# A change to a kernel

A Trainium2 kernel in Tile for eight cores. Each change is traced through the code before it is run; then its result is given, and at the end why.

## The inputs

From the reference program:

~~~python
D_MODEL = 1024
BATCH = 1
SEQ = 256
DEPTH = 2
D_PLE = 256
D_POOL = 512
D_CONV = D_MODEL - D_POOL
POOL_WINDOWS = (2, 4, 8, 16)
N_POOL_GROUPS = len(POOL_WINDOWS)
POOL_GROUP_DIM = D_POOL // N_POOL_GROUPS
CONV_WIDTH = 31
D_IN_PROJ = D_POOL + 2 * D_CONV
D_FF_DENSE = 2816
N_EXPERTS = 8
TOP_K = 2
D_FF_EXPERT = 3584
N_DENSE = (DEPTH + 1) // 2
N_MOE = DEPTH // 2
DEEPNORM_ALPHA = (2.0 * DEPTH) ** 0.25
DEEPNORM_BETA = (8.0 * DEPTH) ** -0.25
LN_EPS = 1e-5
kernel_name = "hybrid_pool_conformer_moe_deepnorm"
_drawn_inputs = setup_float32
def setup_float32(seed: int = 0) -> dict:
    key = jax.random.key(0)
    ks = iter(jax.random.split(key, 32))
    f32 = jnp.float32
    def nrm(shape, scale):
        return jax.random.normal(next(ks), shape, f32) * scale
    def gain(shape):
        return 1.0 + nrm(shape, 0.02)
    L = DEPTH
    return {
        "x": nrm((BATCH, SEQ, D_MODEL), 1.0),
        "p": nrm((DEPTH, BATCH, SEQ, D_PLE), 1.0),
        "w_in": nrm((L, D_MODEL, D_IN_PROJ), D_MODEL ** -0.5),
        "pool_w": nrm((L, N_POOL_GROUPS, POOL_GROUP_DIM, POOL_GROUP_DIM), POOL_GROUP_DIM ** -0.5),
        "pool_scale": gain((L, D_POOL)),
        "conv_w": nrm((L, CONV_WIDTH, D_CONV), CONV_WIDTH ** -0.5),
        "conv_b": nrm((L, D_CONV), 0.02),
        "conv_ln_g": gain((L, D_CONV)),
        "conv_ln_b": nrm((L, D_CONV), 0.02),
        "conv_pw": nrm((L, D_CONV, D_CONV), D_CONV ** -0.5),
        "w_out": nrm((L, D_MODEL, D_MODEL), DEEPNORM_BETA * D_MODEL ** -0.5),
        "ln1_g": gain((L, D_MODEL)),
        "ln1_b": nrm((L, D_MODEL), 0.02),
        "dense_w1": nrm((N_DENSE, D_MODEL, D_FF_DENSE), D_MODEL ** -0.5),
        "dense_w3": nrm((N_DENSE, D_MODEL, D_FF_DENSE), D_MODEL ** -0.5),
        "dense_w2": nrm((N_DENSE, D_FF_DENSE, D_MODEL), DEEPNORM_BETA * D_FF_DENSE ** -0.5),
        "router_w": nrm((N_MOE, D_MODEL, N_EXPERTS), D_MODEL ** -0.5),
        "exp_w1": nrm((N_MOE, N_EXPERTS, D_MODEL, D_FF_EXPERT), D_MODEL ** -0.5),
        "exp_w3": nrm((N_MOE, N_EXPERTS, D_MODEL, D_FF_EXPERT), D_MODEL ** -0.5),
        "exp_w2": nrm((N_MOE, N_EXPERTS, D_FF_EXPERT, D_MODEL), DEEPNORM_BETA * D_FF_EXPERT ** -0.5),
        "ln2_g": gain((L, D_MODEL)),
        "ln2_b": nrm((L, D_MODEL), 0.02),
        "ple_gate_w": nrm((L, D_MODEL, D_MODEL), D_MODEL ** -0.5),
        "ple_w": nrm((L, D_PLE, D_MODEL), DEEPNORM_BETA * D_PLE ** -0.5),
    }
def setup_float32(seed=0):
    import zlib
    import numpy as np
    out = dict(_drawn_inputs(seed))
    spreads = {}
    factors = {'pool_scale': 7.327, 'conv_b': 5.899, 'conv_ln_g': 7.109, 'conv_ln_b': 8.0}
    for name, (base, spread) in spreads.items():
        noise = np.random.default_rng([zlib.crc32(name.encode()), seed]).standard_normal(out[name].shape)
        drawn = base * np.exp(spread * noise) if base else spread * noise
        out[name] = __import__('jax').numpy.asarray(drawn.astype(out[name].dtype))
    for name, factor in factors.items():
        out[name] = (out[name] * factor).astype(out[name].dtype)
    return out
def setup_inputs():
    return {k: jnp.asarray(v).astype(jnp.bfloat16) for k, v in setup_float32(0).items()}
~~~

## The kernel

This version passes the check below.

~~~python
import numpy as np
import ml_dtypes
from concourse import mybir
import concourse.bass as bass
ACT = mybir.ActivationFunctionType
OP = mybir.AluOpType
BF = mybir.dt.bfloat16
F32 = mybir.dt.float32
F32R = mybir.dt.float32r
AX = mybir.AxisListType
ALPHA = 4.0 ** 0.25
EPS = 1e-5
G = [list(range(8))]
def input_shard_spec():
    c = ("core_a", "core_b", "hbm")
    return {
        "pool_w": (None, ("core_a", "core_b"), None, "hbm"),
        "pool_scale": (None, c),
        "conv_w": (None, None, c),
        "conv_b": (None, c),
        "dense_w1": (None, None, c),
        "dense_w3": (None, None, c),
        "dense_w2": (None, c, None),
        "exp_w1": (None, c, None, None),
        "exp_w3": (None, c, None, None),
        "exp_w2": (None, c, None, None),
    }
def _consts():
    bf = ml_dtypes.bfloat16
    ident = np.eye(128, dtype=np.float32)
    band = np.zeros((4, 128, 2, 256), np.float32)
    for g, w in enumerate((2, 4, 8, 16)):
        m = np.zeros((256, 256), np.float32)
        for t in range(256):
            lo = max(0, t - w + 1)
            m[lo : t + 1, t] = 1.0 / min(t + 1, w)
            m[t, t] -= 1.0
        band[g] = m.reshape(2, 128, 256).transpose(1, 0, 2)
    tri = np.triu(np.ones((128, 128), np.float32), 1)
    iota = np.broadcast_to(np.arange(256, dtype=np.float32) - 256.0, (128, 256))
    iota8 = np.broadcast_to(np.arange(8, dtype=np.float32), (128, 8))
    misc = np.concatenate([ident, tri, iota, iota8], axis=1).astype(bf)
    return misc, band.astype(bf)
def kernel(tc, ins, outs):
    nc = tc.nc
    misc_np, band_np = _consts()
    misc_d = nc.inline_tensor(misc_np, name="c_misc")
    band_d = nc.inline_tensor(band_np, name="c_band")
    pid = nc.sync.partition_id()
    pidv = nc.vector.partition_id()
    chain = []
    gates = []
    DEPTH = 4
    SY = mybir.DependencyInfo(mybir.DependencyClass.Sync, mybir.DependencyReason.DATA)
    def load(out, in_):
        d = nc.sync.dma_start(out=out, in_=in_)
        chain.append(d)
        return d
    def wload(out, in_):
        d = nc.sync.dma_start(out=out, in_=in_)
        if len(chain) >= DEPTH:
            tc.add_manual_dep(d.ins, chain[-DEPTH].ins.name, SY, reason="pace")
        while gates:
            tc.add_manual_dep(d.ins, gates.pop().ins.name, SY, reason="gate")
        chain.append(d)
        return d
    from contextlib import ExitStack
    with ExitStack() as es:
        cp = es.enter_context(tc.sbuf_pool(name="const", bufs=1))
        wp = es.enter_context(tc.sbuf_pool(name="wts", bufs=1))
        ap = es.enter_context(tc.sbuf_pool(name="act", bufs=1))
        a2 = es.enter_context(tc.sbuf_pool(name="act2", bufs=2))
        xp = es.enter_context(tc.sbuf_pool(name="xch", bufs=4))
        ep = es.enter_context(tc.sbuf_pool(name="exp", bufs=8))
        pp = es.enter_context(tc.psum_pool(name="ps", bufs=4))
        acc_p = es.enter_context(tc.psum_pool(name="psacc", bufs=1))
        es.enter_context(
            tc.manual_schedule(engines={mybir.EngineType.PE, mybir.EngineType.Activation, mybir.EngineType.DVE, mybir.EngineType.SP})
        )
        nc.scalar.preload_act_table(ACT.Silu)
        x_nat = xp.tile([128, 2, 1024], BF, name="x_nat", tag="X")
        xv = ins["x"][0].rearrange("(b p) c -> p b c", p=128)
        misc = cp.tile([128, 520], BF, name="misc")
        nc.scalar.dma_start(out=misc[:], in_=misc_d[:, :])
        for b in range(2):
            load(x_nat[:, b, :], xv[:, b, :])
        ident = misc[:, 0:128]
        tri = misc[:, 128:256]
        iota = misc[:, 256:512]
        iota8 = misc[:, 512:520]
        win, winp = [None] * 2, [None] * 2
        def load_vg(i, f):
            w = wp.tile([128, 8, 128], BF, name="win_vg", tag="win_vg")
            src = ins["w_in"][i].rearrange("(k p) c -> p k c", p=128)
            f(w[:, :, 0:64], src[:, :, bass.ds(pid * 64 + 512, 64)])
            f(w[:, :, 64:128], src[:, :, bass.ds(pid * 64 + 1024, 64)])
            win[i] = w
        def load_wpl(i, f):
            src = ins["w_in"][i].rearrange("(k p) c -> p k c", p=128)
            wpl = wp.tile([128, 8, 128], BF, name="win_p", tag="win_p")
            f(wpl[:], src[:, :, bass.ds((pid // 2) * 128, 128)])
            winp[i] = wpl
        load_vg(0, load)
        load_wpl(0, load)
        cw = cp.tile([31, 2, 64], BF, name="cw")
        nc.scalar.dma_start(out=cw[:], in_=ins["conv_w"].rearrange("i k c -> k i c"))
        band = cp.tile([128, 2, 256], BF, name="band")
        load(band[:], band_d[bass.ds(pid // 2, 1), :, :, :].rearrange("o p b t -> p (o b) t"))
        GBO = cp.tile([2, 2, 128], BF, name="GBO")
        for q, n in enumerate(("ln2_g", "ln2_b")):
            nc.sync.dma_start(out=GBO[q : q + 1], in_=ins[n][:, bass.ds(pid * 128, 128)].unsqueeze(0))
        vecB = cp.tile([36, 128], BF, name="vecB")
        nc.gpsimd.memset(vecB[:], 0.0)
        nc.gpsimd.dma_start(out=vecB[32:34, 0:64], in_=ins["conv_b"][:, :])
        nc.gpsimd.dma_start(out=vecB[34:36, 0:64], in_=ins["pool_scale"][:, :])
        for j, n in enumerate(("conv_ln_g", "conv_ln_b")):
            nc.gpsimd.dma_start(out=vecB[16 * j : 16 * j + 16, 64:128], in_=ins[n].rearrange("i (r c) -> (i r) c", c=64))
        vecA = cp.tile([64, 128], BF, name="vecA")
        for j, n in enumerate(("ln1_g", "ln1_b", "ln2_g", "ln2_b")):
            nc.gpsimd.dma_start(out=vecA[16 * j : 16 * j + 16, :], in_=ins[n].rearrange("i (k c) -> (i k) c", c=128))
        p_nat = cp.tile([128, 2, 2, 256], BF, name="p_nat")
        nc.gpsimd.dma_start(out=p_nat[:], in_=ins["p"][:, 0].rearrange("i (b t) c -> t i b c", t=128))
        rw8 = cp.tile([8, 128, 8], BF, name="rw8")
        nc.gpsimd.dma_start(out=rw8[:], in_=ins["router_w"][0].rearrange("(k p) e -> k p e", p=128))
        plw, WM, WC = [None] * 2, [None] * 2, [None] * 2
        def load_mix(i, rest=True):
            t = a2.tile([128, 64], BF, name="plw", tag="plw")
            wload(t[:], ins["pool_w"][i, 0])
            plw[i] = t
            t = wp.tile([128, 8, 1024], BF, name="WM", tag="WM")
            srcw = ins["w_out"][i, 0:512].rearrange("(r p) c -> p r c", p=64)
            for h in range(2):
                wload(t[0:64, 4 * h : 4 * h + 4], srcw[:, 4 * h : 4 * h + 4])
            WM[i] = t
            if rest:
                load_cpw(i)
            WC[i] = wp.tile([128, 4, 1024], BF, name="WC", tag="WC")
        def load_cpw(i):
            wload(WM[i][64:128, :, 0:512], ins["conv_pw"][i].rearrange("(r p) c -> p r c", p=64))
        def load_wc(i, h):
            srcw = ins["w_out"][i, 512:1024].rearrange("(k p) c -> p k c", p=128)
            wload(WC[i][:, 2 * h : 2 * h + 2], srcw[:, 2 * h : 2 * h + 2])
        load_mix(0)
        DN = wp.tile([128, 8704], BF, name="DN", tag="DN")
        dw1 = DN[:, 0:2816].rearrange("p (k c) -> p k c", k=8)
        dw3 = DN[:, 2816:5632].rearrange("p (k c) -> p k c", k=8)
        dw2 = DN[:, 5632:8704].rearrange("p (k c) -> p k c", k=3)
        def load_dense():
            wload(dw1, ins["dense_w1"][0].rearrange("(k p) c -> p k c", p=128))
            wload(dw3, ins["dense_w3"][0].rearrange("(k p) c -> p k c", p=128))
        def load_dw2a():
            wload(dw2[:, 0:2, :], ins["dense_w2"][0, 0:256].rearrange("(k p) c -> p k c", p=128))
        def load_dw2b():
            wload(dw2[0:96, 2, :], ins["dense_w2"][0, 256:352])
        ple_w = [None] * 2
        def load_ple(i):
            g = wp.tile([128, 8, 128], BF, name="gw", tag="gw")
            w = wp.tile([128, 2, 128], BF, name="pw", tag="pw")
            wload(g[:], ins["ple_gate_w"][i].rearrange("(k p) c -> p k c", p=128)[:, :, bass.ds(pid * 128, 128)])
            wload(w[:], ins["ple_w"][i].rearrange("(k p) c -> p k c", p=128)[:, :, bass.ds(pid * 128, 128)])
            ple_w[i] = g, w
        ew = []
        pieces = [(c, j) for c in range(14) for j in range(3)]
        def load_pieces(n):
            for _ in range(n):
                c, j = pieces.pop(0)
                if j == 0:
                    ew.append((
                        ep.tile([128, 8, 256], BF, name="ew1", tag="ew1"),
                        ep.tile([128, 8, 256], BF, name="ew3", tag="ew3"),
                        ep.tile([128, 2, 1024], BF, name="ew2", tag="ew2"),
                    ))
                t = ew[c][j]
                if j < 2:
                    src = ins[("exp_w1", "exp_w3")[j]][0, 0, :, c * 256 : (c + 1) * 256].rearrange("(k p) f -> p k f", p=128)
                else:
                    src = ins["exp_w2"][0, 0, c * 256 : (c + 1) * 256, :].rearrange("(k p) f -> p k f", p=128)
                wload(t[:], src)
        onesb = cp.tile([128, 128], BF, name="onesb")
        nc.vector.memset(onesb[:], 1.0)
        ones512 = cp.tile([128, 128], BF, name="ones512")
        nc.vector.memset(ones512[:], 1.0 / 512)
        ones1024 = cp.tile([128, 128], BF, name="ones1024")
        nc.vector.memset(ones1024[:], 1.0 / 1024)
        po = [[acc_p.tile([128, 512], F32, name=f"po{jb}{q}") for q in range(2)] for jb in range(2)]
        def warm(n):
            for _ in range(n):
                nc.tensor.matmul(
                    po[0][0][:].rearrange("p (a f) -> p a f", a=4), onesb[:], onesb[:].unsqueeze(1).to_broadcast([128, 4, 128]),
                    start=True, stop=True,
                )
        warm(6)
        sls = []
        for q in range(3):
            t = cp.tile([128, 256], F32, name=f"esl{q}")
            nc.gpsimd.memset(t[:], 0.0)
            sls.append(t)
        I2 = cp.tile([128, 64], BF, name="I2")
        nc.vector.tensor_add(I2[:], ident[:, 0:64], ident[:, 64:128])
        wT = cp.tile([128, 2, 16], BF, name="wT")
        nc.vector.memset(wT[:], 0.0)
        D = []
        def build_D(i, eng):
            d = cp.tile([128, 16, 64], BF, name=f"D{i}")
            eng.tensor_tensor(
                d[:],
                I2[:].unsqueeze(1).to_broadcast([128, 16, 64]),
                wT[:, i, :].unsqueeze(2).to_broadcast([128, 16, 64]),
                OP.mult,
            )
            D.append(d)
        X = xp.tile([128, 8, 256], BF, name="X0", tag="X")
        for q in range(4):
            pt = pp.tile([128, 2, 256], BF, name="pt", tag="mm")
            for b in range(2):
                for k2 in range(2):
                    k = q * 2 + k2
                    nc.tensor.transpose(pt[:, k2, b * 128 : (b + 1) * 128], x_nat[:, b, k * 128 : (k + 1) * 128], ident)
            if q % 2 == 0:
                nc.vector.tensor_copy(X[:, 2 * q : 2 * q + 2, :], pt[:])
            else:
                nc.scalar.copy(X[:, 2 * q : 2 * q + 2, :], pt[:])
        pt = pp.tile([64, 2, 32], BF, name="ptc", tag="mm")
        for i in range(2):
            nc.tensor.transpose(pt[:, i, 0:31], cw[:, i, :], ident[0:31, 0:31])
        nc.scalar.mul(wT[0:64, :, :], pt[:].rearrange("p i (k o) -> p i k o", o=2)[:, :, :, 0], 0.5)
        nc.scalar.mul(wT[64:128, :, 0:15], pt[:, :, 0:30].rearrange("p i (k o) -> p i k o", o=2)[:, :, :, 1], 0.5)
        build_D(0, nc.vector)
        VA = cp.tile([128, 64], F32, name="VA")
        VB = cp.tile([128, 36], F32, name="VB")
        VAb = cp.tile([128, 64], BF, name="VAb")
        m01 = cp.tile([128, 2], F32, name="m01")
        pT = []
        rwf = cp.tile([128, 8, 8], F32, name="rwf")
        def params_b():
            pt = pp.tile([128, 36], BF, name="ptv", tag="mm")
            nc.tensor.transpose(pt[:], vecB[:], ident[0:36, 0:36])
            nc.vector.tensor_copy(VB[:], pt[:])
        def params_a():
            pt = pp.tile([128, 64], BF, name="ptv", tag="mm")
            nc.tensor.transpose(pt[:], vecA[:], ident[0:64, 0:64])
            nc.vector.tensor_copy(VA[:], pt[:])
            nc.vector.tensor_copy(VAb[:], pt[:])
            nc.vector.tensor_copy(m01[:], ident[:, 0:2])
            own_tokens(X, xf0)
            load_wc(0, 0)
            load_wc(0, 1)
            load_dense()
        def params():
            for i in range(2):
                pt = pp.tile([128, 2, 256], BF, name="ptp", tag="mm")
                for k in range(2):
                    for b in range(2):
                        nc.tensor.transpose(pt[:, k, b * 128 : (b + 1) * 128], p_nat[:, i, b, k * 128 : (k + 1) * 128], ident)
                t = cp.tile([128, 2, 256], BF, name=f"pT{i}")
                nc.scalar.mul(t[:], pt[:], 0.5)
                pT.append(t)
            pt = pp.tile([128, 8, 8], BF, name="ptr", tag="mm")
            for e in range(8):
                nc.tensor.transpose(pt[:, e, :], rw8[:, :, e], ident[0:8, 0:8])
            nc.vector.tensor_copy(rwf[:].rearrange("p k e -> p e k"), pt[:])
            build_D(1, nc.gpsimd)
            for q in range(2):
                nc.vector.memset(po[1][q][:], 0.0)
        def coll(out, in_, **kw):
            with tc.collective(replica_groups=G, shared_outs=[out], sems=1) as cc:
                (recv,) = cc.sems
                inc = cc.remote_dma_broadcast_einops(out, in_, remote_sem=recv, **kw)
                cc.wait_inc(recv, inc, acquire=[out])
        def coll_tok(out, in_):
            with tc.collective(replica_groups=G, shared_outs=[out], sems=1) as cc:
                (recv,) = cc.sems
                inc = 0
                for b in range(2):
                    inc += cc.remote_dma_broadcast_einops(
                        out[:, b], in_[16 * b : 16 * b + 16], remote_sem=recv, repeat="R j f -> S (R j) f"
                    )
                cc.wait_inc(recv, inc, acquire=[out])
        def own_tokens(X, dst):
            v = X[:].rearrange("p k (b r j) -> p k b r j", b=2, r=8)
            dv = dst[:].rearrange("p k (b j) -> p k b j", b=2)
            for b in range(2):
                nc.vector.tensor_copy(dv[:, :, b, :], v[:, :, b, bass.ds(pidv, 1), :].rearrange("p k o j -> p k (o j)"))
        def ln_tail(sl, z, T, g, b, outs_):
            n_ = sl.stop - sl.start
            bt = lambda a: a.unsqueeze(1).to_broadcast([n_, 8, 32])
            bc = lambda a: a.unsqueeze(2).to_broadcast([n_, 8, 32])
            mm = ap.tile([128, 32], F32, name="mm", tag="mm")[sl]
            nc.vector.tensor_copy(mm, T[:, 0, :])
            ve = ap.tile([128, 32], F32, name="ve", tag="ve")[sl]
            nc.vector.tensor_mul(ve, mm, mm)
            nc.vector.scalar_tensor_tensor(ve, T[:, 1, :], EPS, ve, OP.add, OP.subtract)
            nc.vector.tensor_scalar(ve, ve, EPS, None, OP.max)
            sd = ap.tile([128, 32], F32, name="sd", tag="sd")[sl]
            nc.scalar.activation(sd, ve, ACT.Sqrt)
            nc.scalar.preload_act_table(ACT.Silu)
            nz = ap.tile([128, 8, 32], F32, name="nz", tag="nz")[sl]
            nc.vector.tensor_sub(nz, z, bt(mm))
            nc.vector.tensor_mul(nz, nz, bc(g))
            rs = ap.tile([128, 32], F32, name="rs", tag="rs")[sl]
            nc.vector.reciprocal(rs, sd)
            nc.vector.tensor_mul(nz, nz, bt(rs))
            return [nc.vector.tensor_add(o, nz, bc(b)) for o in outs_][0]
        bt = lambda a: a.unsqueeze(1).to_broadcast([128, 8, 32])
        bc = lambda a: a.unsqueeze(2).to_broadcast([128, 8, 32])
        def resid_z(xf, pm, jn, i):
            c0 = jn * 32 + i * 8
            z = ap.tile([128, 8, 32], F32, name="z", tag="z")
            nc.vector.scalar_tensor_tensor(z[:], xf, ALPHA, pm, OP.mult, OP.add)
            sq = ap.tile([128, 8, 32], BF, name="sq", tag="sq")
            nc.scalar.activation(sq[:], z[:], ACT.Square)
            zg = a2.tile([128, 8, 32], BF, name="zgb", tag="xb")
            zi = nc.vector.tensor_mul(zg[:], z[:], bc(VA[:, c0 : c0 + 8]))
            zb = ap.tile([128, 8, 32], BF, name="zb", tag="zb")
            nc.vector.tensor_copy(zb[:], z[:])
            T = pp.tile([128, 2, 32], F32, name="T", tag="mm")
            for r in range(8):
                nc.tensor.matmul(T[:, 1, :], ones1024[:], sq[:, r, :], start=(r == 0), stop=False, skip_group_check=True)
            for r in range(8):
                nc.tensor.matmul(T[:, 0, :], ones1024[:], zb[:, r, :], start=False, stop=(r == 7), skip_group_check=True)
            ST = a2.tile([128, 48], F32, name="ST", tag="ST")
            nm = ap.tile([128, 32], F32, name="nm", tag="mm")
            nc.vector.tensor_scalar(nm[:], T[:, 0, :], -1.0, None, OP.mult)
            ve = ap.tile([128, 32], F32, name="ve", tag="ve")
            nc.vector.tensor_mul(ve[:], nm[:], nm[:])
            nc.vector.scalar_tensor_tensor(ve[:], T[:, 1, :], EPS, ve[:], OP.add, OP.subtract)
            nc.vector.tensor_scalar(ve[:], ve[:], EPS, None, OP.max)
            sd = ap.tile([128, 32], F32, name="sd", tag="sd")
            nc.scalar.activation(sd[:], ve[:], ACT.Sqrt)
            nc.scalar.preload_act_table(ACT.Silu)
            cb0 = ap.tile([128, 32], F32, name="cb0", tag="cb0")
            nc.vector.tensor_scalar(cb0[:], nm[:], m01[:, 0:1], None, OP.mult)
            nc.vector.reciprocal(ST[:, 0:32], sd[:])
            si = nc.vector.scalar_tensor_tensor(ST[:, 32:48].bitcast(BF), sd[:], m01[:, 1:2], cb0[:], OP.mult, OP.add)
            return z, zg, ST, nm, zi, si
        def coll2(o1, i1, o2, i2):
            with tc.collective(replica_groups=G, shared_outs=[o1, o2], sems=2) as cc:
                s1, s2 = cc.sems
                n1 = cc.remote_dma_broadcast_einops(o1, i1, remote_sem=s1, repeat="R p f -> S p R f")
                n2 = cc.remote_dma_broadcast_einops(o2, i2, remote_sem=s2, repeat="R p f -> S p R f")
                cc.wait_inc(s1, n1, acquire=[o1])
                cc.wait_inc(s2, n2, acquire=[o2])
        def send_z(zg, ST, name):
            Z = xp.tile([128, 8, 8, 32], BF, name=name, tag="X")
            S = ap.tile([128, 8, 48], F32, name="STr", tag="STr")
            coll2(Z[:].rearrange("p r k t -> p r (k t)"), zg[:].rearrange("p k t -> p (k t)"), S[:], ST[:])
            return Z, S
        def gb_rows(dst, w, c0, n):
            pr_ = pp.tile([2, n], F32, name="gbr", tag="mm")
            for k in range(8):
                nc.tensor.matmul(pr_[:], VAb[:, c0 + k : c0 + k + 17 : 16], w[:, k, :], start=(k == 0), stop=(k == 7))
            nc.vector.tensor_copy(dst, pr_[:])
        def mixer(i, xk, n4, xo, post, post2):
            pvg = pp.tile([128, 256], F32, name="pvg", tag="mm")
            for k in range(8):
                nc.tensor.matmul(n4(pvg[:]), win[i][:, k, :], xk(k), start=(k == 0), stop=(k == 7))
            sg = ap.tile([64, 256], F32, name="sg", tag="sg")
            nc.scalar.activation(sg[:], pvg[64:128, :], ACT.Tanh, scale=0.5)
            V2 = ap.tile([128, 288], BF, name="V2", tag="V2")
            nc.gpsimd.memset(V2[:, 0:30], 0.0)
            nc.gpsimd.memset(V2[64:128, 284:288], 0.0)
            nc.gpsimd.memset(V2[0:64, 284:288], 0.0)
            nc.vector.scalar_tensor_tensor(V2[0:64, 30:286], sg[:], 1.0, pvg[0:64, :], OP.add, OP.mult)
            nc.vector.tensor_copy(V2[64:128, 29:285], V2[0:64, 30:286])
            pu = pp.tile([128, 256], F32, name="pu", tag="mm")
            for k in range(8):
                nc.tensor.matmul(n4(pu[:]), winp[i][:, k, :], xk(k), start=(k == 0), stop=(k == 7))
            u = ap.tile([128, 256], BF, name="u", tag="u")
            nc.scalar.copy(u[:], pu[:])
            py = pp.tile([64, 256], F32, name="py", tag="mm")
            for k in range(8):
                nc.tensor.matmul(py[:], D[i][:, k, :], V2[:, 2 * k : 2 * k + 256], start=(k == 0), stop=False)
            post()
            pd = pp.tile([128, 2, 64], F32, name="pd", tag="mm")
            for b in range(2):
                nc.tensor.matmul(pd[:, b, :], u[:, b * 128 : (b + 1) * 128], plw[i][:], start=(b == 0), stop=(b == 1), skip_group_check=True)
            for k in range(8, 16):
                nc.tensor.matmul(py[:], D[i][:, k, :], V2[:, 2 * k : 2 * k + 256], start=False, stop=(k == 15))
            d = ap.tile([128, 2, 64], BF, name="d", tag="d")
            nc.vector.tensor_copy(d[:], pd[:])
            ym = ap.tile([128, 8, 32], BF, name="ym", tag="ym")
            perm = lambda a: a.rearrange("p s (b j) -> p b s j", b=2)
            nat = lambda a: a.rearrange("p (b s j) -> p b s j", b=2, s=8)
            nc.scalar.activation(perm(ym[64:128]), nat(py[:]), ACT.Identity, bias=VB[0:64, 32 + i : 33 + i])
            nc.scalar.preload_act_table(ACT.Sqrt)
            ppo = pp.tile([64, 256], F32, name="ppo", tag="mm")
            for b in range(2):
                nc.tensor.matmul(ppo[:], d[:, b, :], band[:, b, :], start=(b == 0), stop=(b == 1))
            gates.append(nc.vector.tensor_scalar(perm(ym[0:64]), nat(ppo[:]), VB[0:64, 34 + i : 35 + i], None, OP.mult))
            YA = a2.tile([128, 8, 32], BF, name="YA", tag="YA")
            coll(YA[:], ym[:], rearrange="R p S t -> S p R t")
            post2()
            warm(4)
            yc = YA[64:128]
            sq = ap.tile([128, 8, 32], BF, name="sqc", tag="sq")
            nc.scalar.activation(sq[64:128], yc, ACT.Square)
            T = pp.tile([128, 2, 32], F32, name="Tc", tag="mm")
            for r in range(8):
                nc.tensor.matmul(T[:, 0, :], ones512[64:128], YA[64:128, r, :], start=(r == 0), stop=False, skip_group_check=True)
            for r in range(8):
                nc.tensor.matmul(T[:, 1, :], ones512[64:128], sq[64:128, r, :], start=False, stop=(r == 7), skip_group_check=True)
            pm = pp.tile([128, 8, 32], F32, name="pm", tag="mm")
            for m in range(8):
                for r in range(8):
                    nc.tensor.matmul(
                        pm[:, m, :], WM[i][0:64, r, m * 128 : (m + 1) * 128], YA[0:64, r, :],
                        start=(m == 0 and r == 0), stop=False, skip_group_check=True,
                    )
            warm(3)
            sn = ap.tile([128, 8, 32], F32, name="sn", tag="sn")
            ln_tail(slice(64, 128), yc, T[64:128], VB[64:128, i * 8 : i * 8 + 8], VB[64:128, 16 + i * 8 : 24 + i * 8], [sn[64:128]])
            s = ap.tile([128, 8, 32], BF, name="s", tag="s")
            nc.scalar.activation(s[64:128], sn[64:128], ACT.Silu)
            nc.scalar.preload_act_table(ACT.Sqrt)
            pc = pp.tile([128, 4, 32], F32, name="pc", tag="mm")
            for m in range(4):
                for r in range(8):
                    nc.tensor.matmul(
                        pc[:, m, :], WM[i][64:128, r, m * 128 : (m + 1) * 128], s[64:128, r, :],
                        start=(m == 0 and r == 0), stop=(m == 3 and r == 7), skip_group_check=True,
                    )
            yv = ap.tile([128, 4, 32], BF, name="yv", tag="yv")
            nc.vector.tensor_copy(yv[:], pc[:])
            for m in range(8):
                for k in range(4):
                    nc.tensor.matmul(
                        pm[:, m, :], WC[i][:, k, m * 128 : (m + 1) * 128], yv[:, k, :],
                        start=False, stop=(m == 7 and k == 3), skip_group_check=True,
                    )
            return pm
        def resid_ln(xf, pm, jn, i, f32_first=False, gate=False, f32=True):
            zb = ap.tile([128, 8, 32], BF, name="zb", tag="zb")
            nc.vector.scalar_tensor_tensor(zb[:], xf, ALPHA, pm, OP.mult, OP.add)
            sq = ap.tile([128, 8, 32], BF, name="sq", tag="sq")
            nc.scalar.activation(sq[:], zb[:], ACT.Square)
            z = ap.tile([128, 8, 32], F32, name="z", tag="z")
            nc.vector.scalar_tensor_tensor(z[:], xf, ALPHA, pm, OP.mult, OP.add)
            T = pp.tile([128, 2, 32], F32, name="T", tag="mm")
            for r in range(8):
                nc.tensor.matmul(T[:, 0, :], ones1024[:], zb[:, r, :], start=(r == 0), stop=False, skip_group_check=True)
            for r in range(8):
                nc.tensor.matmul(T[:, 1, :], ones1024[:], sq[:, r, :], start=False, stop=(r == 7), skip_group_check=True)
            warm(5)
            xo = ap.tile([128, 8, 32], F32, name="xn", tag="xn")
            c0 = jn * 32 + i * 8
            xb = a2.tile([128, 8, 32], BF, name="xb", tag="xb")
            o = [xo[:]] if f32_first else [xb[:], xo[:]] if f32 else [xb[:]]
            first = ln_tail(slice(0, 128), z[:], T[:], VA[:, c0 : c0 + 8], VA[:, c0 + 16 : c0 + 24], o)
            if gate:
                gates.append(first)
            if f32_first:
                nc.scalar.copy(xb[:], xo[:])
            return xo, xb
        def reduce_scatter(pf_bf, mid):
            rc = xp.tile([128, 8, 256], BF, name="rc", tag="X")
            nc.scalar.preload_act_table(ACT.Sqrt)
            coll(rc[:], pf_bf[:], rearrange="R p S t -> S p R t")
            mid()
            warm(4)
            ps = pp.tile([128, 256], F32, name="rs_ps", tag="mm")
            for r in range(8):
                nc.tensor.matmul(ps[:], ident, rc[:, r, :], start=(r == 0), stop=(r == 7))
            return ps[:].rearrange("p (m t) -> p m t", m=8)
        xf0 = ap.tile([128, 8, 32], F32, name="xo", tag="xo")
        pm = mixer(0, lambda k: X[:, k, :], lambda a: a, xf0, params_b, params_a)
        z1, zg1, ST1, nm1, zi, si = resid_z(xf0[:], pm[:], 0, 0)
        gates.append(zi)
        load_dw2a()
        gates.append(si)
        load_dw2b()
        load_ple(0)
        load_vg(1, wload)
        load_wpl(1, wload)
        load_mix(1, rest=False)
        X1, S1 = send_z(zg1, ST1, "X1")
        x1 = ap.tile([128, 8, 32], F32, name="xn", tag="xn")
        nc.vector.tensor_add(x1[:], z1[:], bt(nm1[:]))
        nc.vector.tensor_mul(x1[:], x1[:], bc(VA[:, 0:8]))
        nc.vector.tensor_mul(x1[:], x1[:], bt(ST1[:, 0:32]))
        nc.vector.tensor_add(x1[:], x1[:], bc(VA[:, 16:24]))
        wr = cp.tile([2, 2, 352], BF, name="wr")
        gb_rows(wr[:, 0, :], dw1, 0, 352)
        gb_rows(wr[:, 1, :], dw3, 0, 352)
        warm(3)
        h = ap.tile([128, 3, 256], BF, name="h", tag="hd")
        r8 = lambda a: a.rearrange("p (r t) -> p r t", r=8)
        h13s = []
        for m in range(3):
            mm = 128 if m < 2 else 96
            h13 = pp.tile([128, 2, 256], F32, name="h13", tag="mm")
            for j, w in enumerate((dw1, dw3)):
                for k in range(8):
                    nc.tensor.matmul(
                        r8(h13[0:mm, j, :]), w[:, k, m * 128 : m * 128 + mm], X1[:, :, k, :],
                        start=(j == 0 and k == 0), stop=False, skip_group_check=True,
                    )
            h13s.append(h13)
        for m in range(3):
            mm = 128 if m < 2 else 96
            for j in range(2):
                nc.tensor.matmul(
                    r8(h13s[m][0:mm, j, :]), wr[:, j, m * 128 : m * 128 + mm], S1[0:2, :, 32:48].bitcast(BF),
                    start=False, stop=True, skip_group_check=True,
                )
            rsx = S1[0:mm, :, 0:32]
            a1 = ap.tile([128, 256], F32, name="a1", tag=("P", "Pg")[m % 2])
            nc.vector.tensor_mul(r8(a1[0:mm]), r8(h13s[m][0:mm, 0, :]), rsx)
            sl = a2.tile([128, 256], F32, name="sl", tag="sl")
            nc.scalar.activation(sl[0:mm], a1[0:mm], ACT.Silu)
            a3 = ap.tile([128, 256], F32, name="a3", tag=("Sm", "t2")[m % 2])
            nc.vector.tensor_mul(r8(a3[0:mm]), r8(h13s[m][0:mm, 1, :]), rsx)
            (nc.vector if m == 2 else nc.gpsimd).tensor_mul(h[0:mm, m, :], sl[0:mm], a3[0:mm])
        params()
        def evac_pf(pf, pa, c2):
            o = pf[:].rearrange("p s (m t) -> p m s t", m=8)[:, 2 * c2 : 2 * c2 + 2]
            src = pa[:].rearrange("p j (s t) -> p j s t", s=8)
            if c2 % 2 == 0:
                return nc.vector.tensor_copy(o, src)
            return nc.scalar.copy(o, src)
        pf = xp.tile([128, 8, 256], BF, name="pf", tag="X")
        for c2 in range(4):
            pa = pp.tile([128, 2, 256], F32, name="pa", tag="mm")
            for j in range(2):
                c = c2 * 2 + j
                for m in range(3):
                    mm = 128 if m < 2 else 96
                    nc.tensor.matmul(pa[:, j, :], dw2[0:mm, m, c * 128 : (c + 1) * 128], h[0:mm, m, :], start=(m == 0), stop=(m == 2))
            last = evac_pf(pf, pa, c2)
        gates.append(last)
        load_cpw(1)
        OD = wp.tile([128, 8704], BF, name="OD", tag="DN")
        O = [OD[:, 0:1024], OD[:, 1024:2048]]
        nc.gpsimd.memset(O[1], 0.0)
        NB = 8
        pqs = []
        wg2 = cp.tile([2, 2, 128], BF, name="wg2")
        def ple_pre(i):
            pq = pp.tile([128, 256], F32, name="pq", tag="mm")
            for k in range(2):
                nc.tensor.matmul(pq[:], ple_w[i][1][:, k, :], pT[i][:, k, :], start=(k == 0), stop=(k == 1))
            t = ap.tile([128, 256], F32, name="pqs", tag="pqs")
            nc.vector.tensor_copy(t[:], pq[:])
            pqs.append(t)
            gb_rows(wg2[:, i, :], ple_w[i][0], 32 + i * 8, 128)
        def ple(i, zg, ST):
            Y2, S2 = send_z(zg, ST, "Y2")
            warm(4)
            Y2v = Y2[:].rearrange("p r k (b j) -> p k b r j", b=2)
            S2v = S2[:, :, 0:32].rearrange("p r (b j) -> p b r j", b=2)
            S2c = S2[0:2, :, 32:48].bitcast(BF).rearrange("p r (b j) -> p b r j", b=2)
            pg = pp.tile([128, 2, 256], F32, name="pg", tag="mm")
            for k in range(8):
                nc.tensor.matmul(n4(pg[:, 0, :]), ple_w[i][0][:, k, :], Y2v[:, k], start=(k == 0), stop=False, skip_group_check=True)
            warm(4)
            nc.tensor.matmul(n4(pg[:, 0, :]), wg2[:, i, :], S2c, start=False, stop=False, skip_group_check=True)
            nc.tensor.matmul(n4(pg[:, 1, :]), GBO[:, i, :], S2c, start=False, stop=True, skip_group_check=True)
            zo = ap.tile([128, 256], F32, name="zo", tag="sn")
            for b in range(2):
                nc.vector.tensor_copy(
                    n4(zo[:])[:, b], Y2v[:, bass.ds(pidv, 1), b].rearrange("p o r j -> p (o r) j")
                )
            ga_ = ap.tile([128, 256], F32, name="ga_", tag="tg1")
            nc.vector.tensor_mul(n4(ga_[:]), n4(pg[:, 0, :]), S2v)
            tg = ap.tile([128, 256], F32, name="tg", tag="nz")
            nc.scalar.activation(tg[:], ga_[:], ACT.Tanh, scale=0.5)
            nc.vector.tensor_add(zo[:], pg[:, 1, :], zo[:])
            nc.vector.tensor_mul(n4(zo[:]), n4(zo[:]), S2v)
            t2 = ap.tile([128, 256], F32, name="t2", tag="t2")
            nc.vector.scalar_tensor_tensor(t2[:], tg[:], 1.0, pqs[i][:], OP.add, OP.mult)
            y3b = ap.tile([128, 256], BF, name="y3b", tag="x3b")
            gates.append(nc.vector.tensor_add(y3b[:], zo[:], t2[:]))
            return y3b
        n4 = lambda a: a.rearrange("p (b r j) -> p b r j", b=2, r=8)
        ps = reduce_scatter(pf, lambda: ple_pre(0))
        _, zg2, ST2, _, zi, si = resid_z(x1[:], ps, 1, 0)
        gates.append(zi)
        load_wc(1, 0)
        gates.append(si)
        load_wc(1, 1)
        load_pieces(1)
        x3b = ple(0, zg2, ST2)
        X3 = xp.tile([128, 8, 256], BF, name="X3", tag="X")
        coll(X3[:], x3b[:], repeat="R p f -> S p R f")
        load_pieces(3)
        warm(5)
        x3 = ap.tile([128, 8, 32], F32, name="x3", tag="xo")
        def fill1():
            own_tokens(X3, x3)
            load_pieces(8)
            load_ple(1)
        pm = mixer(1, lambda k: X3[:, k, :], lambda a: a, x3, lambda: None, fill1)
        y1, y1b = resid_ln(x3[:], pm[:], 0, 1, f32_first=True)
        pl = pp.tile([32, 8], F32, name="pl", tag="mm")
        for k in range(8):
            nc.tensor.matmul(pl[:], y1[:, k, :], rwf[:, k, :], start=(k == 0), stop=(k == 7))
        yt = ap.tile([32, 8, 128], BF, name="yt", tag="yt")
        ptys = []
        for hh_ in range(2):
            pty = pp.tile([32, 4, 128], BF, name="pty", tag="mm")
            for k in range(4):
                nc.tensor.transpose(pty[:, k, :], y1b[:, 4 * hh_ + k, :], ident)
            ptys.append(pty)
        nc.scalar.copy(yt[:, 0:4], ptys[0][:])
        L = ap.tile([32, 8], F32, name="L", tag="L")
        nc.vector.tensor_copy(L[:], pl[:])
        m8 = ap.tile([32, 8], F32, name="m8", tag="m8")
        i8 = ap.tile([32, 8], mybir.dt.uint32, name="i8", tag="i8")
        nc.vector.max(m8[:], L[:])
        dm = ap.tile([32, 1], F32, name="dm", tag="dm")
        nc.vector.tensor_sub(dm[:], m8[:, 0:1], m8[:, 1:2])
        nc.vector.max_index(i8[:], m8[:], L[:])
        i8f = ap.tile([32, 8], F32, name="i8f", tag="i8f")
        nc.vector.tensor_copy(i8f[:], i8[:])
        th = ap.tile([32, 1], F32, name="th", tag="th")
        nc.scalar.activation(th[:], dm[:], ACT.Tanh, scale=0.5)
        nc.scalar.copy(yt[:, 4:8], ptys[1][:])
        w12 = ap.tile([32, 2], F32, name="w12", tag="w12")
        nc.vector.tensor_scalar(w12[:, 0:1], th[:], 0.5, 0.5, OP.mult, OP.add)
        nc.vector.tensor_scalar(w12[:, 1:2], th[:], -0.5, 0.5, OP.mult, OP.add)
        ga = ap.tile([32, 8], F32, name="ga", tag="ga")
        gb = ap.tile([32, 8], F32, name="gb", tag="gb")
        nc.vector.tensor_scalar(ga[:], iota8[0:32], i8f[:, 0:1], w12[:, 0:1], OP.is_equal, OP.mult)
        nc.vector.tensor_scalar(gb[:], iota8[0:32], i8f[:, 1:2], w12[:, 1:2], OP.is_equal, OP.mult)
        gates.append(nc.vector.tensor_add(ga[:], ga[:], gb[:]))
        load_pieces(12)
        GA = ap.tile([128, 2, 8], F32, name="GA", tag="GA")
        XT = xp.tile([128, 2, 1024], BF, name="XT", tag="X")
        ytf = yt[:].rearrange("p k c -> p (k c)")
        with tc.collective(replica_groups=G, shared_outs=[XT[:], GA[:]], sems=2) as cc:
            sx, sg = cc.sems
            ix = ig = 0
            for b in range(2):
                ix += cc.remote_dma_broadcast_einops(XT[:, b], ytf[16 * b : 16 * b + 16], remote_sem=sx, repeat="R j f -> S (R j) f")
            for b in range(2):
                ig += cc.remote_dma_broadcast_einops(GA[:, b], ga[16 * b : 16 * b + 16], remote_sem=sg, repeat="R j f -> S (R j) f")
            cc.wait_inc(sg, ig, acquire=[GA[:]])
            cc.wait_inc(sx, ix, acquire=[XT[:]])
        warm(4)
        hps = []
        for q in range(3):
            t = pp.tile([128, 2, 256], F32, name="eh13", tag="mm")
            nc.scalar.activation(t[:, 1, :], iota, ACT.Copy, scale=0.0)
            hps.append(t)
        gap_ = GA[:, :, bass.ds(pidv, 1)].rearrange("p b o -> p (b o)")
        mkb = ap.tile([128, 2], BF, name="mkb", tag="mkb")
        nc.vector.tensor_scalar(mkb[:], gap_, 0.0, None, OP.is_gt)
        gate = ap.tile([128, 2], F32, name="gate", tag="gate")
        nc.vector.tensor_copy(gate[:], gap_)
        pr = pp.tile([128, 4], F32, name="pr", tag="mm")
        nc.tensor.matmul(pr[:, 2:3], onesb[:], mkb[:, 0:1], start=True, stop=False, skip_group_check=True)
        nc.tensor.matmul(pr[:, 2:3], onesb[:], mkb[:, 1:2], start=False, stop=False, skip_group_check=True)
        nc.tensor.matmul(pr[:, 0:1], tri, mkb[:, 0:1], start=False, stop=False, skip_group_check=True)
        nc.tensor.matmul(pr[:, 1:2], onesb[:], mkb[:, 0:1], start=False, stop=False, skip_group_check=True)
        nc.tensor.matmul(pr[:, 1:2], tri, mkb[:, 1:2], start=False, stop=True, skip_group_check=True)
        cnt = ap.tile([1, 2], mybir.dt.int32, name="cnt", tag="cnt")
        nc.vector.tensor_scalar(cnt[:, 0:1], pr[0:1, 2:3], 1.0, None, OP.max)
        nc.vector.tensor_scalar(cnt[:, 1:2], pr[0:1, 2:3], 128.0, 511.0, OP.is_gt, OP.mult)
        rk = ap.tile([128, 2], F32, name="rk", tag="rk")
        nc.vector.scalar_tensor_tensor(rk[:], mkb[:], -256.0, pr[:, 0:2], OP.mult, OP.add)
        P = ap.tile([128, 2, 256], BF, name="P", tag="P")
        Pg = ap.tile([128, 2, 256], BF, name="Pg", tag="Pg")
        for b in range(2):
            nc.vector.tensor_scalar(P[:, b, :], iota, rk[:, b : b + 1], None, OP.is_equal)
        dyn = {}
        for en, eng in (("pe", nc.tensor), ("act", nc.scalar), ("dve", nc.vector)):
            rn = eng.value_load(cnt[0:1, 0:1], min_val=1, max_val=256)
            rb = eng.value_load(cnt[0:1, 1:2], min_val=0, max_val=511)
            regs = [eng.shape_register(q) for q in range(3)]
            if en == "pe":
                eng.move_shape(regs, [[(1, rn)], [(1, rb + 1)], [(1, (rb + 1) // 2 + 1 - (rb + 1) // 512)]])
            else:
                eng.move_shape(regs, [[(1, rn)], [(1, rn), (256, 2)], [(1, rb + 1)]])
            dyn[en] = regs
        dy = lambda a, en, j=0: a.shape_from_register(dyn[en][j])
        for b in range(2):
            nc.gpsimd.tensor_scalar(Pg[:, b, :], iota, rk[:, b : b + 1], gate[:, b : b + 1], OP.is_equal, OP.mult)
        XG = xp.tile([128, 8, 256], BF, name="XG", tag="X")
        for kp in range(4):
            if kp < 2:
                pa = po[0][kp][:].rearrange("p (j t) -> p j t", j=2)
            else:
                pa = pp.tile([128, 2, 256], F32, name="pxg", tag="mm")[:]
            for j in range(2):
                k = kp * 2 + j
                for b in range(2):
                    nc.tensor.matmul(dy(pa[:, j, :], "pe"), XT[:, b, k * 128 : (k + 1) * 128], dy(P[:, b, :], "pe"), start=(b == 0), stop=(b == 1))
            if kp % 2 == 1:
                nc.vector.tensor_copy(dy(XG[:, 2 * kp : 2 * kp + 2, :], "dve", 1), dy(pa, "dve", 1))
            else:
                nc.scalar.activation(dy(XG[:, 2 * kp : 2 * kp + 2, :], "act", 1), dy(pa, "act", 1), ACT.Copy)
        NF = 28
        def up(f):
            a, b3, _ = ew[f // 2]
            h13 = hps[f % 3]
            ff = f % 2
            for j, w in enumerate((a, b3)):
                for k in range(8):
                    nc.tensor.matmul(dy(h13[:, j, :], "pe"), w[:, k, ff * 128 : (ff + 1) * 128], dy(XG[:, k, :], "pe"), start=(k == 0), stop=(k == 7))
            sl = sls[f % 3]
            nc.scalar.activation(dy(sl[:], "act"), dy(h13[:, 0, :], "act"), ACT.Silu)
            hh = a2.tile([128, 256], BF, name="ehh", tag="ehh")
            nc.vector.tensor_mul(hh[:], sl[:], h13[:, 1, :])
            return hh
        def down(f, hh):
            e2 = ew[f // 2][2]
            ff = f % 2
            for q in range(2):
                nc.tensor.matmul(
                    po[0][q][:], hh[:, 0:128], e2[:, ff, q * 512 : (q + 1) * 512],
                    start=(f == 0), stop=(f == NF - 1), skip_group_check=True,
                )
            for q in range(2):
                nc.tensor.matmul(
                    dy(po[1][q][:], "pe", 1), hh[:, 128:256], dy(e2[:, ff, q * 512 : (q + 1) * 512], "pe", 1),
                    start=(f == 0), stop=(f == NF - 1), skip_group_check=True,
                )
        prev = None
        for f in range(NF):
            hh = up(f)
            if prev is not None:
                down(f - 1, prev)
                if f % 2 == 0 and (f - 1) // 2 + NB < 14:
                    load_pieces(3)
            prev = hh
            if f == 3:
                ptS = pp.tile([128, 2, 256], BF, name="ptS", tag="mm")
                for jb in range(2):
                    for b in range(2):
                        nc.tensor.transpose(ptS[:, jb, b * 128 : (b + 1) * 128], Pg[:, b, jb * 128 : (jb + 1) * 128], ident)
                Sm = ap.tile([128, 2, 256], BF, name="Sm", tag="Sm")
                for jb in range(2):
                    nc.scalar.copy(
                        Sm[:, jb].rearrange("p (s b j) -> p b s j", s=8, b=2), ptS[:, jb].rearrange("p (b s j) -> p b s j", s=8, b=2)
                    )
        down(NF - 1, prev)
        nc.vector.tensor_copy(O[0][:, 0:512], po[0][0][:])
        nc.scalar.copy(O[0][:, 512:1024], po[0][1][:])
        nc.vector.tensor_copy(dy(O[1][:, 0:512], "dve", 2), dy(po[1][0][:], "dve", 2))
        nc.scalar.activation(dy(O[1][:, 512:1024], "act", 2), dy(po[1][1][:], "act", 2), ACT.Copy)
        pf = xp.tile([128, 8, 256], BF, name="pf2", tag="X")
        for c2 in range(4):
            pa = pp.tile([128, 2, 256], F32, name="pa2", tag="mm")
            for j in range(2):
                c = c2 * 2 + j
                nc.tensor.matmul(pa[:, j, :], O[0][:, c * 128 : (c + 1) * 128], Sm[:, 0, :], start=True, stop=False)
                nc.tensor.matmul(dy(pa[:, j, :], "pe", 2), O[1][:, c * 128 : (c + 1) * 128], dy(Sm[:, 1, :], "pe", 2), start=False, stop=True)
            evac_pf(pf, pa, c2)
        ps = reduce_scatter(pf, lambda: ple_pre(1))
        _, zg4, ST4, _, _, _ = resid_z(y1[:], ps, 1, 1)
        y3b = ple(1, zg4, ST4)
        ot = ap.tile([128, 2, 128], BF, name="ot", tag="yt")
        for b in range(2):
            pt = pp.tile([128, 128], BF, name="ptf", tag="mm")
            nc.tensor.transpose(pt[:], y3b[:, b * 128 : (b + 1) * 128], ident)
            (nc.vector.tensor_copy, nc.scalar.copy)[b](ot[:, b, :], pt[:])
        OUTt = xp.tile([128, 2, 8, 128], BF, name="OUT", tag="X")
        coll(OUTt[:], ot[:], repeat="R p b f -> S p b R f")
        OUT = OUTt[:].rearrange("p b r f -> p b (r f)")
        ov = outs[0][0].rearrange("(b p) c -> p b c", p=128)
        nc.sync.dma_start(out=ov[:, 0, :], in_=OUT[:, 0])
        nc.scalar.dma_start(out=ov[:, 1, :], in_=OUT[:, 1])
~~~

## The check

Each version is built for the chip and then run in the instruction-level simulator with its race detector on. The run must end, and the outputs must be finite and agree with the reference within bounds. A version can fail by a data race, a semaphore race, a deadlock, NaN or inf, wrong values, a read of memory that it has not written, or a refusal by the build. The simulator fills memory that was never written with NaN and refuses most reads of bytes that still belong to an earlier tile. Tile gives a tile its slot at its first write; tiles of one tag take their slots in the order in which the code first writes them, while other ready work may be reordered; a deadlock over slots is found when the kernel is built.

## Change 1, to the kernel above

~~~diff
--- before.py
+++ after.py
@@ -478,15 +478,26 @@
         nc.vector.tensor_mul(x1[:], x1[:], bc(VA[:, 0:8]))
         nc.vector.tensor_mul(x1[:], x1[:], bt(ST1[:, 0:32]))
         nc.vector.tensor_add(x1[:], x1[:], bc(VA[:, 16:24]))
-        wr = cp.tile([2, 2, 352], BF, name="wr")
-        gb_rows(wr[:, 0, :], dw1, 0, 352)
-        gb_rows(wr[:, 1, :], dw3, 0, 352)
-        warm(3)
+        MM = (128, 128, 96)
+        rowc = pp.tile([128, 6, 2], F32, name="rowc", tag="mm")
+        for j, w in enumerate((dw1, dw3)):
+            for m in range(3):
+                for k in range(8):
+                    nc.tensor.matmul(
+                        rowc[0 : MM[m], 2 * m + j, :], w[:, k, m * 128 : m * 128 + MM[m]], VAb[:, k : k + 17 : 16],
+                        start=(j == 0 and m == 0 and k == 0), stop=(j == 1 and m == 2 and k == 7), skip_group_check=True,
+                    )
+            if j == 0:
+                warm(3)
+        rowb = cp.tile([128, 6, 2], BF, name="rowb")
+        nc.scalar.copy(rowb[:, 0:4], rowc[:, 0:4])
+        nc.scalar.copy(rowb[0:96, 4:6], rowc[0:96, 4:6])
+        wr = cp.tile([2, 6, 128], BF, name="wr")
         h = ap.tile([128, 3, 256], BF, name="h", tag="hd")
         r8 = lambda a: a.rearrange("p (r t) -> p r t", r=8)
         h13s = []
-        for m in range(3):
-            mm = 128 if m < 2 else 96
+        def d_up(m):
+            mm = MM[m]
             h13 = pp.tile([128, 2, 256], F32, name="h13", tag="mm")
             for j, w in enumerate((dw1, dw3)):
                 for k in range(8):
@@ -495,11 +506,11 @@
                         start=(j == 0 and k == 0), stop=False, skip_group_check=True,
                     )
             h13s.append(h13)
-        for m in range(3):
-            mm = 128 if m < 2 else 96
+        def d_fix(m):
+            mm = MM[m]
             for j in range(2):
                 nc.tensor.matmul(
-                    r8(h13s[m][0:mm, j, :]), wr[:, j, m * 128 : m * 128 + mm], S1[0:2, :, 32:48].bitcast(BF),
+                    r8(h13s[m][0:mm, j, :]), wr[:, 2 * m + j, 0:mm], S1[0:2, :, 32:48].bitcast(BF),
                     start=False, stop=True, skip_group_check=True,
                 )
             rsx = S1[0:mm, :, 0:32]
@@ -509,8 +520,24 @@
             nc.scalar.activation(sl[0:mm], a1[0:mm], ACT.Silu)
             a3 = ap.tile([128, 256], F32, name="a3", tag=("Sm", "t2")[m % 2])
             nc.vector.tensor_mul(r8(a3[0:mm]), r8(h13s[m][0:mm, 1, :]), rsx)
-            (nc.vector if m == 2 else nc.gpsimd).tensor_mul(h[0:mm, m, :], sl[0:mm], a3[0:mm])
-        params()
+            return sl, a3
+        def d_h(m, sl, a3):
+            nc.vector.tensor_mul(h[0 : MM[m], m, :], sl[0 : MM[m]], a3[0 : MM[m]])
+        d_up(0)
+        ptw = pp.tile([2, 6, 128], BF, name="ptw", tag="mm")
+        for q in range(6):
+            nc.tensor.transpose(ptw[:, q, 0 : MM[q // 2]], rowb[0 : MM[q // 2], q, :], ident[0 : MM[q // 2], 0 : MM[q // 2]])
+        nc.scalar.copy(wr[:, 0:4, :], ptw[:, 0:4, :])
+        nc.scalar.copy(wr[:, 4:6, 0:96], ptw[:, 4:6, 0:96])
+        d_up(1)
+        f0 = d_fix(0)
+        d_up(2)
+        f1 = d_fix(1)
+        d_h(0, *f0)
+        d_h(1, *f1)
+        f2 = d_fix(2)
+        warm(1)
+        d_h(2, *f2)
         def evac_pf(pf, pa, c2):
             o = pf[:].rearrange("p s (m t) -> p m s t", m=8)[:, 2 * c2 : 2 * c2 + 2]
             src = pa[:].rearrange("p j (s t) -> p j s t", s=8)
@@ -571,7 +598,7 @@
             gates.append(nc.vector.tensor_add(y3b[:], zo[:], t2[:]))
             return y3b
         n4 = lambda a: a.rearrange("p (b r j) -> p b r j", b=2, r=8)
-        ps = reduce_scatter(pf, lambda: ple_pre(0))
+        ps = reduce_scatter(pf, lambda: (params(), ple_pre(0)))
         _, zg2, ST2, _, zi, si = resid_z(x1[:], ps, 1, 0)
         gates.append(zi)
         load_wc(1, 0)
~~~

### Trace

1. The hunks in order.
 - Hunk 1 drops the two `gb_rows` calls for `wr`. It adds PSUM tile `rowc` [128,6,2] (tag `mm`), const tile `rowb` [128,6,2] and a reshaped `wr` [2,6,128], and turns the up-loop into `d_up`.
 - Hunk 2 turns the fix-loop into `d_fix`, indexing `wr[:, 2 * m + j, 0:mm]`.
 - Hunk 3 moves the `h` product to VectorE in `d_h`, adds PSUM tile `ptw` [2,6,128] BF (tag `mm`), interleaves the calls and removes `params()`.
 - Hunk 4 calls `params()` in the `mid` of the first `reduce_scatter`, before `ple_pre(0)`.

2. `rowc` accumulation. `start` is true only at j=0, m=0, k=0. That write covers 128 partitions and columns 0:2. By the Trainium skill's PSUM page, it clears the has_written bits of the whole 2 KiB bank on all four quadrants.
 - First trips: m=0, k=0 overwrites columns 0:2, and k=1..7 add.
 - Middle trip: j=0, m=1, k=0 goes to `2 * m + j` = 2, whose bits are clear, so it overwrites; k=1 adds.
 - Last trip: j=1, m=2 goes to slot 5 on partitions 0:96, overwriting at k=0 and adding to k=7, where `stop` is set.
 Does `warm(3)` between j=0 and j=1 clear those bits? It writes `po[0][0]`, a separate bank. The sums survive.

3. Operands and values of `rowc`. The stationary is `w[:, k, m*128 : m*128+MM[m]]`, with columns 0:128, 128:256 and 256:352, inside 352. The moving operand is `VAb[:, k : k + 17 : 16]`, columns k and k+16. `vecA` rows are 16*j + 8*i + k, so these are `ln1_g` and `ln1_b` of layer 0, the pair that `gb_rows(…, 0, 352)` took. `VAb` is written in `params_a`, called as `post2` of the first mixer, before this point. The result is the transpose of the former rows.

4. `rowb` reads. `rowb[:, 0:4]` takes slots 0 to 3, all 128 partitions written; `rowb[0:96, 4:6]` takes slots 4 and 5 on the 96 written partitions. Are partitions 96:128 of slots 4 and 5 read later? The transposes use `rowb[0 : MM[q // 2], q, :]`; q=4,5 gives 96. Unwritten bytes stay unread.

5. `ptw`. Each transpose takes [MM,2] with identity [MM,MM] to [2,MM]. Slot q starts at byte 256·q; 128 or 96 elements is even and contiguous, so every pair is an aligned word as the PSUM page demands for 2-byte transposes. The tile is 1536 bytes, within one bank. Each transpose may clear bits in that bank, but nothing accumulates there, and the data stays. The ACT copies read slots 0:4 in full and 4:6 in columns 0:96, exactly what was written. All six transposes and both copies touch one bank from two engines; the tile dependency puts the copies after the transposes.

6. `wr` use. q = 2m+j matches `wr[:, 2 * m + j, 0:mm]`. Row 0 is the gain sum, meeting S1 row 0, which is −mean (`m01[:, 0:1]` picks partition 0); row 1 is the bias sum, meeting the deviation on partition 1. Rounding to bf16 occurs once, in `rowb`, and the transpose only moves it. Same values as before, apart from accumulation detail.

7. Slots of `mm` (four banks; `po` holds the other four). First writes run T, rowc, h13₀, ptw, h13₁, h13₂, pa₀. Say T=s0, rowc=s1, h13₀=s2, ptw=s3. Then h13₁ needs T free: its VectorE reads in `resid_z` come earlier. h13₂ needs rowc free: the two ACT copies precede. pa₀ needs ptw or h13₀ free: their readers are the two ACT `wr` copies and the `a1` and `a3` products of `d_fix(0)`, all emitted before pa₀. Does PE wait on ACT while ACT waits on PE? ACT's `wr` copies need `ptw`, which PE issues after `d_up(0)` and before `d_fix(0)`. The chain only points backwards in every queue: no cycle.

8. Open groups in `h13`. h13₀ stays open across ptw and h13₁, each in its own bank. `d_fix(0)` adds onto columns whose bits are set. `d_fix(2)` covers 96 partitions, the quadrants its own start cleared and wrote. This closes.

9. SBUF reuse. `a1` tags are P, Pg, P; `a3` tags Sm, t2, Sm; `sl` has two slots. Trip m=2 needs P from a1₀ (read by silu₀), sl's first slot and Sm, both read by `d_h(0)`. VectorE order is fix0, fix1, d_h(0), d_h(1), fix2, d_h(2), so the releasing read precedes the reusing write. Had `d_h(0)` come after fix2, a3₂ would wait for ever; it does not. `d_h` inputs both start at partition 0, so the two-SBUF-input quadrant rule is met.

10. SBUF space. The sum is near the limit, so in bytes, small tiles rounded up to 32: exp 98304, wts 48640, xch 16384, const 20384, act 22688, act2 5760: 212160. `wr` grows 1408 to 1536 and `rowb` adds 24, rounded to 32: 212320, against about 208 KiB. It fits, by about 500 bytes.

11. Moved `params()`. It writes `pT`, `rwf`, `D[1]` and `po[1]`. First readers: `ple_pre(0)` uses `pT[0]`, and the lambda's tuple evaluates `params()` first; `D[1]` is read in mixer 1; `rwf` at the router; `po[1]` in `down`. Nothing read them between the old and new places; `warm` uses only `po[0][0]`. `D.append` still follows `D[0]`.

12. Slots and queues there. ptp, ptp, ptr, pq, gbr, rs_ps follow pa₃, each evacuated on ACT or VectorE before the fourth-next is needed. `build_D(1, nc.gpsimd)` now follows the `O[1]` memset on GpSimd, which waits only for the last dense readers of the DN slot; it needs only I2 and `wT`. Could GpSimd block the exchange? None of its inputs comes from `rc`, so no circular wait forms. The ACT work is scalings, which need no table beyond the one active.

13. Weighing. Nothing found leads to a failure. The riskiest new access is the shared-bank accumulation in `rowc` with a single `start`; the whole-bank, all-quadrant clear by the first 128-partition write closes it. Second is the reuse of `sl` and Sm, closed by `d_h(0)` before `d_fix(2)`. The narrow SBUF margin leaves residual doubt. The forecast is a pass.

Verdict before the run: it passes the check (chance of passing: 90 in 100).

### Result

The version passed the check.

## Why change 1 passed

A near version read memory that it had not written, or went out of bounds:

~~~text
concourse.bass_interp.WorkerFailure: Worker process crashed during simulation: 1 (exit code 1), 2 (exit code 1), 3 (exit code 1), 4 (exit code 1), 5 (exit code 1), 6 (exit code 1), 7 (exit code 1), 8 (exit code 1)
Worker 1 raised RuntimeError: Attempt to read data for psum tensor rowc_553 (id: 21) accessed memory that's potentially conflicting with
- Tc_312 (line 397, id: 17)
(The other workers' errors are in this exception's `raised`, and on stderr.)
~~~

From that version to this one:

~~~diff
--- before.py
+++ after.py
@@ -491,5 +491,6 @@
                 warm(3)
         rowb = cp.tile([128, 6, 2], BF, name="rowb")
-        nc.scalar.copy(rowb[:], rowc[:])
+        nc.scalar.copy(rowb[:, 0:4], rowc[:, 0:4])
+        nc.scalar.copy(rowb[0:96, 4:6], rowc[0:96, 4:6])
         wr = cp.tile([2, 6, 128], BF, name="wr")
         h = ap.tile([128, 3, 256], BF, name="h", tag="hd")
~~~

It holds because `rowb` takes from `rowc` only what matmuls wrote. `rowc` is [128,6,2], but at m=2 the output is `rowc[0 : MM[m], 2 * m + j, :]` with `MM[2]` = 96. Partitions 96 to 127 of slots 4 and 5 are never written. The two copies `rowb[:, 0:4]` and `rowb[0:96, 4:6]` leave that corner out, and the transposes for q = 4 and 5 take 96 partitions, so nothing reads it later.

The near version copied `rowb[:], rowc[:]` and was refused with "potentially conflicting with - Tc_312". With `bufs=4`, tag `mm` is first written in the order Tc, pm, pc, T, rowc, and by the message `rowc` gets Tc's slot. Slots 4 and 5 are bytes 32 to 47 of each partition, and Tc's 256 bytes cover them. On partitions 96 to 127 they still belonged to Tc. The message names the pair; the exact bytes follow from the code.

The deciding rule is the check's: most reads of bytes that still belong to an earlier tile are refused, this ACT copy's among them. In the near version the stale values would have gone only to a part of `rowb` that no transpose reads, so by the code its results would not change; not run on a chip.

The trace in hindsight. Step 4 decided it: slots 4 and 5 are copied only on the 96 written partitions, and the transposes read no more. It did not name the tile whose bytes lie there, which the message gives as Tc. Step 13 ranked the `rowc` accumulation as riskiest, while the near run broke at the copy of step 4.

Step 12's order of `build_D` after the `O[1]` memset rests on a guess, since Pool is not among the `manual_schedule` engines; its argument needs no such order. The pass settles the doubts on space (about 500 bytes left, recounted), slot cycles and the moved `params()` for the build and the simulator only.

To carry over. When a loop fills a rotating PSUM tile with pieces of unequal partition count, compare each evacuating copy with the partitions written per slot. A whole-tile copy also reads the short pieces' gap, which may still belong to the slot's previous tile.
